# A change to a kernel

A Trainium2 kernel in raw Bass. Each change is traced through the code before it is run; then its result is given, and at the end why.

## The inputs

From the reference program:

~~~python
D_MODEL = 1024
BATCH = 1
SEQ = 256
DEPTH = 2
N_A_LAYERS = DEPTH // 2
N_B_LAYERS = DEPTH - N_A_LAYERS
D_FF = 4 * D_MODEL
NORM_EPS = 1e-6
NEG = -1e30
DIFF_HEAD_DIM = 64
DIFF_HEADS = D_MODEL // (2 * DIFF_HEAD_DIM)
Q_BLOCK = 128
REL_BUCKETS = 32
REL_MAX_DIST = 128
REL_HEADS = 2 * DIFF_HEADS
NSA_HEAD_DIM = 64
NSA_HEADS = D_MODEL // NSA_HEAD_DIM
NSA_KV_HEADS = 4
NSA_GROUP = NSA_HEADS // NSA_KV_HEADS
CMP_LEN = 32
CMP_STRIDE = 16
CMP_HIDDEN = 256
SLC_LEN = 64
SLC_TOPK = 16
SLC_FORCED_LOCAL = 2
FORCE_BONUS = 1e4
WINDOW = 512
NSA_Q_BLOCK = 32
NSA_IN_COLS = NSA_HEADS * NSA_HEAD_DIM + 3 * NSA_HEADS
KV_COLS = 6 * NSA_KV_HEADS * NSA_HEAD_DIM
N_MIXERS = 2
MLA_HEADS = 8
MLA_Q_RANK = 384
MLA_KV_RANK = 256
MLA_NOPE_DIM = 128
MLA_ROPE_DIM = 64
MLA_V_DIM = 128
ROPE_THETA = 10000.0
MOBA_HEADS = 8
MOBA_HEAD_DIM = D_MODEL // MOBA_HEADS
MOBA_BLOCK = 256
MOBA_TOP_K = 3
REL_MAX_DISTANCE = 1024
D_FF_2 = 4 * D_MODEL
RMS_EPS = 1e-6
N_MOBA_LAYERS = DEPTH // 2
def setup_inputs(seed=0):
    out = dict(first_inputs(seed))
    for name, value in second_inputs(seed + 1).items():
        if name != "x":
            out[name + "_2"] = value
    return out
def setup_inputs(seed=0):
    import zlib
    import numpy as np
    out = dict(_drawn_inputs(seed))
    spreads = {}
    factors = {'attn_norm': 4.466,
     'a_subln': 5.865,
     'kv_ada_b': 5.941,
     'kv_norm': 8.0,
     'cmp_pos': 4.32,
     'mla_q_a_norm_2': 8.0,
     'mla_q_nope_norm_2': 8.0,
     'mla_q_rope_norm_2': 8.0,
     'mla_k_nope_norm_2': 8.0,
     'mla_k_rope_norm_2': 8.0,
     'moba_q_norm_2': 8.0,
     'moba_k_norm_2': 8.0}
    for name, (base, spread) in spreads.items():
        noise = np.random.default_rng([zlib.crc32(name.encode()), seed]).standard_normal(out[name].shape)
        drawn = base * np.exp(spread * noise) if base else spread * noise
        out[name] = __import__('jax').numpy.asarray(drawn.astype(out[name].dtype))
    for name, factor in factors.items():
        out[name] = (out[name] * factor).astype(out[name].dtype)
    return out
~~~

## The kernel

This version passes the check below. Parts that the changes do not touch are left out, as marked.

~~~python
from contextlib import ExitStack
import math
import numpy as np
import concourse.bass as bass
from concourse import mybir
F32 = mybir.dt.float32
F32R = mybir.dt.float32r
I32 = mybir.dt.int32
F16 = mybir.dt.float16
BF16 = mybir.dt.bfloat16
ALU = mybir.AluOpType
ACT = mybir.ActivationFunctionType
AX = mybir.AxisListType.X
P = 128
D = 1024
T = 256
TT = T // P
KT = D // P
FF = 4 * D
W = 512
# ... lines 21 to 29 left out
NCMP = (T - 32) // 16 + 1
LAM_INIT = 0.8 - 0.6 * math.exp(-0.3 * 0)
GELU_C = math.sqrt(2.0 / math.pi)
BANKS = 4
# ... lines 34 to 46 stand in the diff
              ("subln", 1), ("qan", 3), ("kvan", 2), ("qnn", 1), ("knn", 1), ("mqn", 1), ("mkn", 1), ("fn", 8)]
def param_columns():
    col, at = {}, 0
    for name, n in PARAM_ROWS:
        col[name] = at
        at += n
    return col, at
def pow2_split(value, bits, parts):
    out = []
    for _ in range(parts - 1):
        e = math.floor(math.log2(abs(value))) if value else 0
        q = 2.0 ** (e - bits + 1)
        head = math.floor(value / q) * q
        out.append(head)
        value -= head
    return out + [value]
def weight_plan():
    plan = []
# ... lines 65 to 76 left out
    def ada(layer, cs):
        return [((f"ada{layer}", c), (f"ada{layer}", 0, c * W), KT, W, tok(KT, 0, W)) for c in cs]
# ... lines 79 to 90 left out
    def ada_part(c, k):
        return (("ada0", c), ("ada0", 0, c * W), KT, W, [((k, k + 2), (0, W))])
    def a_v(c):
        return mat("a_in", D, 3 * D, "tttttt")[4 + c][1:3] + (W, tok(KT, 0, W))
    def a_qk(h):
        return [(("a_qk", h), ("a_in", 0, h * P), KT, P, [((0, KT), (0, P)), ((0, KT), (D, D + P))])]
# ... lines 97 to 113 stand in the diff
    plan += mix(mlp("m0"), ada(0, range(10, 12)) + ada("kv", range(4)) + ada(1, range(6)))
    w_kv, b_in = mat("w_kv", D, 1536, ["f", "ft", "ft"]), mat("b_in", D, 1072, "fft")
    cmp = [(("cmp_w1", s), ("cmp_w1", s, 0), 16, 256, tok(16, 0, 256)[j:j + 1]) for j in range(4) for s in range(2)]
    q_rest = b_in[1]
    plan += ada(1, range(6, 8)) + w_kv[:2] + cmp + w_kv[2:] + b_in[:1] + b_in[2:]
    plan += [q_rest[:4] + (q_rest[4][:2],), (("b_in_end", 1),) + q_rest[1:4] + (q_rest[4][2:],)]
    b_out = mat("b_out", D, D, "tt")
    for tag, lo, hi in (("b_out", 0, 2), ("b_out_mid", 2, 3), ("b_out_end", 3, 4)):
        plan += [((tag, c[0][1]),) + c[1:4] + (c[4][lo:hi],) for c in b_out]
        plan += ada(1, range(8, 10)) if lo == 0 else []
    plan += mix(mlp("m1"), ada(1, range(10, 12)))
    plan += [(("l_in", 0), ("l_in", 0, 0), KT, 384, tok(KT, 0, 384)), (("l_in", 1), ("l_in", 0, 384), KT, 320, tok(KT, 0, 320))]
    l_uq = [(("l_uq", c), ("l_uq", 0, c * 384), 3, 384, tok(3, 0, 384)) for c in range(4)]
    l_ukv, l_o = mat("l_ukv", 256, 2048, "tttt"), mat("l_o", D, D, "tt")
    for half in range(2):
# ... lines 129 to 138 left out
def build(nc, dram, out):
    col, n_cols = param_columns()
    plan = weight_plan()
# ... lines 142 to 152 left out
    with ExitStack() as ctx:
        def sb(name, shape, dt=F32):
            return ctx.enter_context(nc.sbuf_tensor(name, shape, dt))
        sems = {}
        def sem(name):
            if name not in sems:
                sems[name] = ctx.enter_context(nc.semaphore(name))
            return sems[name]
        wring = sb("wring", [P, SLOTS, PIECE])
        x_res = sb("x_res", [P, TT, D])
        h_hi = sb("h_hi", [P, KT, T], F32R)
        h_lo = sb("h_lo", [P, KT, T], F32R)
        whi = sb("whi", [P, PIECES, PIECE], F32R)
        wlo = sb("wlo", [P, PIECES, PIECE], F32R)
        def in_turn(name, elements, others):
            with nc.sbuf_tensor(name, [P, elements], F32) as first:
# ... lines 169 to 172 left out
        qk_t = arena[:, 0:4096].rearrange("p (h c) -> p h c", c=W)
# ... lines 174 to 177 left out
        v_tok = arena[:, 4096:6144].rearrange("p (t c) -> p t c", t=TT)
# ... lines 179 to 181 left out
        xn = sb("xn", [P, TT, D])
        extra, (hk_hi, hk_lo) = in_turn("extra", 4096, [("hk_hi", [P, KT, T]), ("hk_lo", [P, KT, T])])
# ... lines 184 to 191 left out
        params = sb("params", [P, n_cols])
        mod = sb("mod", [P, 112])
        gs = sb("gs", [P, KT])
# ... lines 195 to 198 left out
        ident = sb("ident", [P, P])
# ... lines 200 to 280 left out
            return lk[:, t, h, :]
        bank = ctx.enter_context(nc.psum_tensor("bank", [P, BANKS, W], F32))
        ps_s = ctx.enter_context(nc.psum_tensor("ps_s", [P, 2, W], F32))
# ... lines 284 to 289 stand in the diff
        drained = [sem(f"drained{i}") for i in range(BANKS)]
        matvec_done = sem("matvec_done")
        mod_drained = sem("mod_drained")
# ... lines 293 to 306 left out
        uses = {}
        piece_of = {}
        n_uses = [0]
        owed = [0] * BANKS
        def bank_take(pe, key, readers=1):
            b = n_uses[0] % BANKS
            if owed[b]:
                pe.wait_ge(drained[b], owed[b])
            owed[b] += readers
            uses[key] = (b, n_uses[0] // BANKS + 1, owed[b])
            piece_of[key] = len(read_end) - 1
            n_uses[0] += 1
            return b
# ... lines 320 to 326 left out
        def keep_ahead(who, p, n=PIECES):
            while p >= 0 and next_split[who] < min(p + n, len(pieces)):
                split[who](next_split[who])
                next_split[who] += 1
        def bank_full(eng, key):
            if eng.engine in (mybir.EngineType.Activation, mybir.EngineType.DVE):
                keep_ahead("act" if eng.engine == mybir.EngineType.Activation else "dve", piece_of[key])
            b, n, _ = uses[key]
            eng.wait_ge(filled[b], n)
            return bank[:, b, :]
        def bank_emptied(eng, key):
# ... lines 338 to 344 stand in the diff
            return max(drain_order.index(ada_order[c]) for c in chunks) + 1
        early = (ada_order[8:10], [xn[:, 0, i * W:(i + 1) * W] for i in range(2)], xn[:, 1, 0:W])
        late = ada_order[22:26]
        ROOT_EIGHTH = math.sqrt(0.125)
        def ada_index(key):
            return ada_order.index(key)
        def matvec_index(key):
            return matvec_order.index(key)
        block = ctx.enter_context(nc.Block())
        @block.tensor
        def _(pe):
            def mod_columns(key):
                i = matvec_index(key)
                b = bank_take(pe, ("mod", key))
# ... lines 359 to 362 left out
                last.then_inc(filled[b], 1)
            def pool_columns(all_sums, key, total):
# ... lines 365 to 370 left out
                last.then_inc(filled[b], 1)
            def turn(name, t, src=xn, tiles=KT):
                for half in range(2):
                    key = (name, "turn", 2 * t + half)
                    b = bank_take(pe, key)
                    piece_of[key] = -1
                    for i in range(min(4, tiles - 4 * half)):
                        j = 4 * half + i
                        last = nc.tensor.transpose(bank[:, b, i * P:(i + 1) * P], src[:, t, j * P:(j + 1) * P],
                                                   ident[:, :])
                    last.then_inc(filled[b], 1)
            def keep_warm(n, to=None):
                if to is None:
# ... lines 384 to 386 left out
                    to = bank[:, b, 0:P]
                for _ in range(n):
                    nc.tensor.matmul(to, ident[:, :], ident[:, :], start=True, stop=True)
            def turn_normed(name, t, outs=1):
                if t == 0:
                    keep_warm(10)
                pe.wait_ge(sem("normed"), TT * NORMS.index(name) + t + 1)
# ... lines 394 to 415 left out
            def turned(name, t, outs=1):
                pe.wait_ge(sem(f"{name}_split"), 2 * (t + 1) * outs)
# ... lines 418 to 420 left out
            def piece_over(ins, bank_use=None):
# ... lines 422 to 425 left out
                else:
                    b, n, _ = uses[bank_use]
                    ins.then_inc(filled[b], 1)
# ... lines 429 to 435 left out
            def by_feature(key, src, n, name=None, ready=None):
                for g in range(n // T):
                    use = (name or key, g) if name else key + (g,)
# ... lines 439 to 449 left out
            def by_token(key, src, kt, readers=1, first_k=0, between=None, apart=False, step=None):
                uses_ = [key + ("tok", t) for t in range(TT)]
                banks = [bank_take(pe, use, readers) for use in uses_]
                p0 = len(read_end)
                def part(t, p):
# ... lines 455 to 488 left out
            def gate_rows(name, first):
                pe.wait_ge(mod_drained, drained_by(first // 4, first // 4 + 1))
                for g in range(2):
                    b = bank_take(pe, (name, "gate", g))
                    for j in range(4):
                        c = first + 4 * g + j
                        last = nc.tensor.matmul(bank[:, b, j * P:(j + 1) * P], mod[:, c:c + 1].to_broadcast([P, P]),
                                                ident[:, :], start=True, stop=True)
                    last.then_inc(filled[b], 1)
# ... lines 498 to 565 left out
            def late_rows(i, k0=0, k1=KT):
# ... lines 567 to 570 left out
                for k in range(k0, k1):
# ... lines 572 to 577 left out
                    if k % 2:
                        freed[load] = (sem("late_half"), i + 1) if k < 4 else (filled[b], uses["late_rows", i][1])
                    if k == 3:
                        last.then_inc(sem("late_half"), 1)
                if k1 == KT:
                    last.then_inc(filled[b], 1)
            def late_columns(i):
# ... lines 585 to 589 left out
                last.then_inc(filled[b], 1)
            def lookup(s):
# ... lines 592 to 597 left out
                last.then_inc(filled[b], 1)
            def mlp(tag, ada=(), before_last=None, beside=None, inside=None):
                ada = list(ada)
                wait = token_split if tag in LAZY else half_split
                y = [ps_s[:, 0, :], ps_s[:, 1, :], ps_p[:, 0, :], ps_p[:, 1, :]]
                def up(c):
                    by_feature((f"{tag}_w1", c), (h_hi, h_lo), W, ready=(lambda k: wait(tag, k)) if c == 0 else None)
# ... lines 605 to 610 left out
                def down(c):
# ... lines 612 to 631 left out
                    read_end.append((sem("mlp_y"), 4 * int(tag[1]) + 4))
# ... lines 633 to 647 left out
            def ada_rows(i):
                key = ("ada0", opening[i])
                for k in range(KT):
                    load = load_of[key, k - k % 2, 0]
                    if k % 2 == 0:
                        load_wait(pe, load)
                    r = 32 * (k % 4)
                    last = nc.tensor.matmul(early_banks[i][r:r + 32, :], c_pad[:, k, :], loaded(load)[:, k % 2, :],
                                            start=(k < 4), stop=(k >= 4), skip_group_check=True)
                    if k == 3:
                        last.then_inc(sem("early_half"), 1)
                last.then_inc(sem("early_rows"), 1)
                for k in range(0, KT, 2):
                    freed[load_of[key, k, 0]] = (sem("early_half" if k < 4 else "early_rows"), i + 1)
            def ada_columns(i):
                pe.wait_ge(sem("early_sums"), i + 1)
                for j in range(4):
# ... lines 665 to 686 stand in the diff
                p = piece_wait()
                wh, wl = piece_view(whi, p), piece_view(wlo, p)
                k0, k1 = pieces[p][1]
                for t in range(TT):
                    for k in range(k0, k1):
                        at = (slice(None), k, slice(t * P, (t + 1) * P))
                        last = product(bank[:, banks[t], 0:W], (src[0][at], src[1][at]),
                                       (wh[:, k - k0, :], wl[:, k - k0, :]), k == 0, k == KT - 1)
                    if end:
                        piece_of[key + ("tok", t)] = p - 3
# ... lines 697 to 702 stand in the diff
                for k in range(KT):
                    last = product(bank[:, b, i * T:(i + 1) * T], (wh[:, k, :], wl[:, k, :]),
                                   (h_hi[:, k, :], h_lo[:, k, :]), k == 0, k == KT - 1)
                piece_over(last, ("a_qk", head) if i else None)
                piece_of["a_qk", head] = p
            def out_end(key, src, banks, name=None):
                for t in range(TT):
                    for c in range(2):
                        use = (key, c, "tok", t)
# ... lines 712 to 714 left out
                        for k in range(k0, k1):
                            at = (slice(None), k, slice(t * P, (t + 1) * P))
# ... lines 717 to 721 left out
                        else:
                            last.then_inc(filled[banks[c][0]], 1)
# ... lines 724 to 749 left out
            def diff_mix(u):
# ... lines 751 to 758 left out
                p_, v_ = pt[:, u % 2, :], v_tok[:, :, u * P:(u + 1) * P]
                nc.tensor.matmul(o[:, 0:P], p_[:, 0:P], v_[:, 0, :], start=True, stop=True)
                nc.tensor.matmul(o[:, P:T], p_[:, P:2 * P], v_[:, 0, :], start=True, stop=False)
                nc.tensor.matmul(o[:, P:T], p_[:, 2 * P:3 * P], v_[:, 1, :], start=False, stop=True).then_inc(
                    filled[uses["diff_o", u][0]] if u < 6 else sem("diff_mixed"), 1)
            def diff_back(u):
# ... lines 765 to 768 left out
                if u:
                    pe.wait_ge(sem("diff_low"), u)
                for t in range(TT):
# ... lines 772 to 798 stand in the diff
                    diff_mix(slot_head(s - 2))
                if s in MOD_SLOTS:
                    mod_columns(matvec_order[MOD_SLOTS.index(s)])
                if s == 7:
                    gate_rows("a0", 16)
            pe.wait_ge(matvec_done, 4)
            pool_columns([acc[:, 0, :]] + early[1], "early_mod", 2)
            out_banks = [token_banks(("a_out", 0))]
            pe.wait_ge(sem("diff_low"), 4)
            token_piece(("a_out", 0), out_banks[0], out_of, False)
            diff_turns(6)
            diff_scores(7)
            token_piece(("a_out", 0), out_banks[0], out_of, False)
# ... lines 812 to 814 left out
            token_piece(("a_out", 0), out_banks[0], out_of, False)
            diff_turns(7)
            out_banks.append(token_banks(("a_out", 1)))
            token_piece(("a_out", 1), out_banks[1], out_of, False)
# ... lines 819 to 871 left out
            def cmp_scores(half):
# ... lines 873 to 875 left out
                banks = [bank_take(pe, ("cmp_scores", half, m)) for m in range(2)]
                for t in range(TT):
                    for j in range(4):
                        for m in range(2):
# ... lines 880 to 884 left out
                            if t == TT - 1 and j == 3:
                                last.then_inc(filled[banks[m]], 1)
            def cmp_turn(half):
# ... lines 888 to 893 left out
                last.then_inc(filled[b], 1)
# ... lines 895 to 1272 left out
        def whole(g, o):
            if o:
                return arena[:, g * W:(g + 1) * W].rearrange("p (i t) -> p i t", t=P)
            return xn[:, g // 2, (g % 2) * W:(g % 2 + 1) * W].rearrange("p (i t) -> p i t", t=P)
        def tile_part(g, n):
            return slice(None), slice(4 * (g % 2), 4 * (g % 2) + n), slice((g // 2) * P, (g // 2 + 1) * P)
        rstd_at = {}
        @block.vector
        def _(dve):
            done = sem("dve_done")
            n_done = [0]
            def link(ins):
                ins.then_inc(done, 1)
                n_done[0] += 1
            def settle():
                dve.wait_ge(done, n_done[0])
# ... lines 1289 to 1301 left out
            def matvec(key, k0=0, k1=KT):
                i = matvec_index(key)
                a = acc[:, i % 3, :]
                for k in range(k0, k1):
                    load = load_of[key, k - k % 2, 0]
                    w = loaded(load)[:, k % 2, :]
                    if k % 2 == 0:
                        load_wait(dve, load)
                    settle()
                    if k == 0:
                        ins = v.tensor_scalar(a, w, c_col[:, 0:1], None, ALU.mult)
                    else:
                        ins = v.scalar_tensor_tensor(a, w, c_col[:, k:k + 1], a, ALU.mult, ALU.add)
                    if k < KT - 1:
                        link(ins)
                        if k % 2:
                            freed[load] = (done, n_done[0])
                if k1 == KT:
                    ins.then_inc(matvec_done, 1)
                    freed[load] = (matvec_done, i + 1)
# ... lines 1322 to 1350 left out
                                ALU.mult).then_inc(sem("gains_ready"), 1)
            def split_turned(name, t, outs, tiles=KT):
                for g in (2 * t, 2 * t + 1):
                    n = min(4, tiles - 4 * (g % 2))
                    for o, (hi, lo, gn, sh) in enumerate(outs):
                        f = whole(g, o)[:, 0:n, :]
                        part = tile_part(g, n)
                        if g % 2 == 0:
                            src = bank_full(dve, (name, "turn", g))
                            if gn is None:
                                ins = [v.tensor_copy(f, src[:, 0:n * P].rearrange("p (i t) -> p i t", t=P))]
                            else:
                                ins = [v.tensor_scalar(f[:, i, :], src[:, i * P:(i + 1) * P], gn[:, i:i + 1],
                                                       sh[:, i:i + 1] if sh is not None else None, ALU.mult,
                                                       *([ALU.add] if sh is not None else []))
                                       for i in range(n)]
                            for i in ins[:-1]:
                                link(i)
                            if o == len(outs) - 1:
                                ins[-1].then_inc(drained[uses[(name, "turn", g)][0]], 1)
                                bank_emptied(dve, (name, "turn", g))
                            else:
                                link(ins[-1])
                            settle()
                            link(v.tensor_copy(hi[part], f))
                            settle()
                        else:
                            dve.wait_ge(sem(f"{name}_high"), t * len(outs) + o + 1)
                        v.tensor_tensor(lo[part], f, hi[part].bitcast(F32), ALU.subtract).then_inc(
                            sem(f"{name}_split"), 1)
            def split_even(name, t, outs):
                for o, (hi, lo, gn, sh) in enumerate(outs):
                    f = whole(2 * t, o)
                    part = tile_part(2 * t, 4)
# ... lines 1385 to 1397 left out
            def split_odd(name, t, outs):
                for o, (hi, lo, gn, sh) in enumerate(outs):
                    part = tile_part(2 * t + 1, 4)
# ... lines 1401 to 1408 left out
            def scaled_even(name, t, out, o=0):
                hi, lo, gn, sh = out
                f, part = whole(2 * t, o), tile_part(2 * t, 4)
# ... lines 1412 to 1419 left out
            def scaled_odd(name, t, out, o=0):
                hi, lo, _, _ = out
                part = tile_part(2 * t + 1, 4)
# ... lines 1423 to 1432 left out
                dve.wait_ge(sem("gains_ready"), gains)
# ... lines 1434 to 1491 left out
            def mlp(tag, ada=(), other=None, last=None):
                ada = list(ada)
# ... lines 1494 to 1547 left out
            def gate(name):
                for g in range(2):
                    src = bank_full(dve, (name, "gate", g))
                    v.tensor_copy(gate_row[:, g * W:(g + 1) * W], src).then_inc(drained[uses[(name, "gate", g)][0]], 1)
# ... lines 1552 to 1628 left out
            v.tensor_copy(c_pad[:, :, 0], c_col[:, :]).then_inc(sem("c_ready"), 1)
            for t in range(TT):
                at = rstd(1, D, ("a0", t))
                rstd_wait()
                v.tensor_scalar(xn[:, t, :], x_res[:, t, :], rs[:, at:at + 1], None, ALU.mult).then_inc(sem("normed"), 1)
# ... lines 1634 to 1638 left out
            v.tensor_reduce(lam[:, 1:2], lam_in[:, 2, :], AX, ALU.add).then_inc(sem("lam_dots"), 1)
            def opening_drain(i):
                c = opening[i]
                first = col["ada_b0"] + 4 * c
# ... lines 1643 to 1665 stand in the diff
            link(v.tensor_scalar(lam[:, 3:4], lam[:, 2:3], LAM_INIT, None, ALU.subtract))
            def diff_scores(u):
                dve.wait_ge(sem("diff_scored"), u + 1)
                for m in range(2):
                    if u:
                        dve.wait_ge(sem("diff_exped"), 4 * u - 2 + 2 * m)
                    for t in range(TT):
                        lo, hi = (0, P) if t == 0 else (P, STRIP)
                        v.tensor_tensor_reduce(sc[:, m, lo:hi], ps_s[:, m, lo:hi], bias1_v[:, 2 * u + m, T - (hi - lo):T],
# ... lines 1675 to 1689 left out
            def diff_even(u):
# ... lines 1691 to 1694 left out
                src = bank_full(dve, ("diff_o", u)) if u < 6 else ps_s[:, u - 6, :]
# ... lines 1696 to 1698 left out
                    if t == 0:
                        link(ins)
                ins.then_inc(drained[uses["diff_o", u][0]] if u < 6 else sem("diff_evened"), 1)
            def diff_low(u):
# ... lines 1703 to 1726 stand in the diff
                if slot_head(s - 3) is not None:
                    diff_low(slot_head(s - 3))
                if s in MOD_SLOTS:
# ... lines 1730 to 1736 stand in the diff
            diff_even(5)
            keep_ahead("dve", p + 1)
            diff_combine(7)
# ... lines 1740 to 1748 left out
            gain(gs, "mn0", 32)
# ... lines 1750 to 1762 left out
            dve.wait_ge(sem("gains_ready"), 4)
# ... lines 1764 to 1769 left out
            def late_drain(i):
# ... lines 1771 to 1773 left out
                v.tensor_tensor(mod[:, 4 * (22 + i):4 * (23 + i)], src[:, 0:4], params[:, at:at + 4],
                                ALU.add).then_inc(drained[uses[key][0]], 1)
                bank_emptied(dve, key)
                v.memset(stat[:, 1:2], 0.0).then_inc(mod_drained, 1)
            v.memset(blocks[:, :, :, :, NCMP:16].rearrange("p s l g n -> p (s l) (g n)"), 0.0)
            for s in range(2):
# ... lines 1780 to 1790 left out
                v.memset(stat[:, 0:1], 0.0).then_inc(drained[uses[("w_kv", 0, s)][0]], 1)
# ... lines 1792 to 1801 left out
            x0, arg, part = gel[:, 0, :], gel[:, 1, :], gel[:, 2, :]
            v.tensor_copy(x0, src).then_inc(drained[uses["cmp_hidden"][0]], 1)
# ... lines 1804 to 1810 left out
            v.tensor_tensor(arg, arg, part, ALU.mult).then_inc(sem("gelu_arg"), 1)
# ... lines 1812 to 1817 left out
            v.tensor_tensor(part, x0, part, ALU.mult).then_inc(sem("cmp_act"), 1)
# ... lines 1819 to 1822 left out
            v.tensor_copy(k_cmp[:, :, 0:16], src[:, 0:64].rearrange("p (g n) -> p g n", n=16)).then_inc(
                drained[uses["k_cmp"][0]], 1)
            src = bank_full(dve, "v_cmp")
            v.tensor_copy(v_cmp, src[:, 0:256].rearrange("p (g c) -> p g c", g=4)).then_inc(drained[uses["v_cmp"][0]], 1)
# ... lines 1827 to 1835 left out
            def cmp_centre(half):
                for m in range(2):
                    key = ("cmp_scores", half, m)
                    src = bank_full(dve, key)[:, 0:128].rearrange("p (t j n) -> p t j n", t=TT, n=16)
                    v.tensor_tensor(s_cmp[:, :, 8 * half + m:8 * half + 8:2, 0:NCMP], src[:, :, :, 0:NCMP],
                                    cmask[:, 0, :, :].unsqueeze(2).to_broadcast([P, TT, 4, NCMP]),
                                    ALU.add).then_inc(drained[uses[key][0]], 1)
# ... lines 1843 to 1969 left out
            def bias_steps(j):
# ... lines 1971 to 1978 left out
                if j % 8 == 5 and 0 <= j // 8 - 2 < LOOKUPS:
                    s = j // 8 - 2
                    src = bank_full(dve, ("bias2", s)).rearrange("p (m k h) -> p k h m", k=4, h=8)
                    to = bias2.rearrange("p h (k c) -> p k h c", k=4)[:, :, :, 16 * s:16 * s + 16]
# ... lines 1983 to 2216 left out
        def _(act):
# ... lines 2218 to 2221 left out
            a.dma_start(params[:, :], dram["params"]).then_inc(sem("param_in"), 16)
            for t in range(TT):
                a.dma_start(x_res[:, t, :], dram["x"][0, t * P:(t + 1) * P, :]).then_inc(sem("x_in"), 16)
            a.dma_start(ident[:, :], dram["ident"]).then_inc(sem("ident_in"), 16)
# ... lines 2226 to 2257 left out
            def split_high(p):
# ... lines 2259 to 2261 left out
                a.activation(piece_view(whi, p), raw_view(p), ACT.Copy).then_inc(hi_ready, 1)
# ... lines 2263 to 2267 left out
            def split_turned(name, t, outs, tiles=KT):
                g = 2 * t + 1
                n = tiles - 4
                for o, (hi, lo, gn, sh) in enumerate(outs):
                    f = whole(g, o)[:, 0:n, :]
                    src = bank_full(act, (name, "turn", g))
                    if gn is None:
                        ins = [a.activation(f, src[:, 0:n * P].rearrange("p (i t) -> p i t", t=P), ACT.Copy)]
                    elif sh is None:
                        ins = [a.activation(f[:, i, :], src[:, i * P:(i + 1) * P], ACT.Identity,
                                            scale=gn[:, 4 + i:5 + i]) for i in range(n)]
                    else:
                        ins = [a.activation(f[:, i, :], src[:, i * P:(i + 1) * P], ACT.Identity,
                                            scale=gn[:, 4 + i:5 + i], bias=sh[:, 4 + i:5 + i]) for i in range(n)]
                    if o == len(outs) - 1:
                        ins[-1].then_inc(drained[uses[(name, "turn", g)][0]], 1)
                        bank_emptied(act, (name, "turn", g))
                    else:
                        ins[-1].then_inc(sem("act_done"), 1)
                        n_act[0] += 1
                        act.wait_ge(sem("act_done"), n_act[0])
                    a.activation(hi[tile_part(g, n)], f, ACT.Copy).then_inc(sem(f"{name}_high"), 1)
            n_act = [0]
            def half_squares(name, t, n, junk):
# ... lines 2292 to 2296 left out
                part = arena[:, junk + (2 * t + n) * W:junk + (2 * t + n + 1) * W]
# ... lines 2298 to 2300 left out
            def scaled_odd(name, t, out, o=0):
                hi, _, gn, sh = out
                f, part = whole(2 * t + 1, o), tile_part(2 * t + 1, 4)
                act.wait_ge(sem("scaled_turned"), 4 * FAST.index(name) + 2 * t + 2)
                for i in range(4):
                    ins = a.activation(f[:, i, :], x_turned[t][1][:, i * P:(i + 1) * P], ACT.Identity,
                                       scale=gn[:, 4 + i:5 + i], bias=sh[:, 4 + i:5 + i])
                ins.then_inc(sem("act_done"), 1)
                n_act[0] += 1
                act.wait_ge(sem("act_done"), n_act[0])
                a.activation(hi[part], f, ACT.Copy).then_inc(sem(f"{name}_high"), 1)
            def scaled_norm(name, out, gains, junk, early, last, beside=None):
# ... lines 2313 to 2316 left out
                act.wait_ge(sem("gains_ready"), gains)
# ... lines 2318 to 2324 left out
            def drain(key, dst, cols, scale=None, func=ACT.Copy):
                src = bank_full(act, key)
                if scale is None:
                    ins = a.activation(dst, src[:, cols[0]:cols[1]], func)
                else:
                    ins = a.activation(dst, src[:, cols[0]:cols[1]], ACT.Copy if isinstance(scale, float) else ACT.Identity,
                                       scale=scale)
                ins.then_inc(drained[uses[key][0]], 1)
            def attention(name, units, pairs):
# ... lines 2334 to 2344 left out
                def copy(v_):
# ... lines 2346 to 2348 left out
                    a.activation(pt[:, v_ % 2, :], ps_p[:, v_ % 2, 0:STRIP], ACT.Copy).then_inc(copied, 1)
# ... lines 2350 to 2362 left out
            def mlp(tag):
                for b in range(2 * FF // W):
# ... lines 2365 to 2368 left out
                    a.activation(hidden[:, b % 3, :], src, ACT.Relu).then_inc(drained[uses[key][0]], 1)
                    bank_emptied(act, key)
                    c, half = b // 2, b % 2
                    if c >= 2:
                        act.wait_ge(*read_end[first_piece[(f"{tag}_w2", c - 2)] + 3])
                    a.activation(g_hi[:, c % 2, 2 * half:2 * half + 2, :],
# ... lines 2375 to 2392 stand in the diff
                    bank_full(act, ("diff_o", u - 2))
                a.activation(pt[:, u % 2, :], ps_p[:, 0, 0:STRIP], ACT.Copy).then_inc(sem("diff_copied"), 1)
            def diff_exps(u):
                if u >= 2:
                    act.wait_ge(sem("diff_turned"), u - 1)
                for m in range(2):
                    for t in range(TT):
                        lo, hi = (0, P) if t == 0 else (P, STRIP)
                        act.wait_ge(sem("diff_maxed"), 4 * u + 2 * m + t + 1)
                        a.activation(ex[:, 2 * (u % 2) + m, lo:hi], sc[:, m, lo:hi], ACT.Exp, scale=-1.0,
                                     bias=nmax[:, 2 * u + m, t:t + 1],
                                     accum_out=rsum[:, 2 * u + m, t:t + 1]).then_inc(sem("diff_exped"), 1)
            def diff_squares(u):
                if u < 6:
                    o = bank_full(act, ("diff_o", u))
                else:
                    act.wait_ge(sem("diff_mixed"), u - 5)
                    o = ps_s[:, u - 6, :]
# ... lines 2411 to 2413 left out
                a.activation(o_square, o[:, 0:P], ACT.Square, scale=rinv[:, 2 * u, 0:1],
                             accum_out=ss[:, at:at + 1]).then_inc(sem("diff_squared"), 1)
                act.wait_ge(sem("diff_squared"), u + 1)
                a.activation(o_square, o[:, P:T], ACT.Square, scale=rinv[:, 2 * u, 1:2],
                             accum_out=ss[:, at + 1:at + 2]).then_inc(ss_ready, 1)
            def diff_high(u):
# ... lines 2420 to 2430 stand in the diff
                    diff_copy(slot_head(s - 2))
# ... lines 2432 to 2447 stand in the diff
            keep_ahead("act", p + 1)
            diff_high(5)
            diff_squares(6)
# ... lines 2451 to 2458 left out
            scaled_norm("m0", (h_hi, h_lo, gs, mod[:, 24:32]), 2, 4096, last - 2, last)
            mlp("m0")
            def late_sums(i):
                key = ("late_rows", i)
                a.activation(row_sums[i], bank_full(act, key), ACT.Copy).then_inc(drained[uses[key][0]], 1)
# ... lines 2464 to 2467 left out
            def nsa_kv(w):
# ... lines 2469 to 2475 left out
                ins.then_inc(drained[uses[(name, 0)][0]], 1)
                for t in range(TT):
                    drain(("w_kv", 1 + w, "tok", t), v_nsa[:, w, t, :], (0, 256))
            def q_drain(i):
                drain(("q", i), q_t[:, 2 * i:2 * i + 2, :].rearrange("p j t -> p (j t)"), (0, W), 0.125)
# ... lines 2481 to 2484 left out
            def cmp_copy(half):
                drain(("cmp_turn", half), pt_cmp[:, 2 * half:2 * half + 2, :].rearrange("p g t -> p (g t)"), (0, W))
            def nsa_exps(b, m):
                if b >= 2:
                    act.wait_ge(sem("nsa_turned"), 2 * b - 3 + m)
                for t in range(TT):
# ... lines 2491 to 2493 left out
                    a.activation(ex[:, 2 * (b % 2) + m, lo:hi], sc[:, m, lo:hi], ACT.Exp, scale=-1.0,
                                 bias=nmax[:, i, t:t + 1], accum_out=rsum[:, i, t:t + 1]).then_inc(sem("nsa_exped"), 1)
            def nsa_copy(b):
# ... lines 2497 to 2499 left out
                a.activation(pt_nsa[b % 2][:, 1, :], ps_p[:, 0, 0:STRIP], ACT.Copy).then_inc(sem("nsa_copied_odd"), 1)
            def nsa_high(j):
                act.wait_ge(sem("nsa_mixed"), 2 * j + 2)
                a.activation(o_hi[:, j, :], ps_p[:, 1, 0:T], ACT.Copy).then_inc(sem("nsa_high"), 1)
            nsa_kv(0)
            act.wait_ge(sem("gelu_arg"), 1)
            a.activation(gel[:, 2, :], gel[:, 1, :], ACT.Exp, scale=-2.0 * GELU_C).then_inc(sem("gelu_exp"), 1)
# ... lines 2507 to 2509 left out
            a.activation(cmp_hid[:, :, 0:P], src[:, 0:256].rearrange("p (i c) -> p i c", i=2), ACT.Copy).then_inc(
                drained[uses["cmp_hid"][0]], 1)
            q_drain(0)
            q_drain(1)
            for t in range(TT):
                src = bank_full(act, ("b_in", 2, "tok", t))
                a.activation(gates[:, t, :], src[:, 0:48], ACT.Exp, scale=-1.0).then_inc(
                    drained[uses[("b_in", 2, "tok", t)][0]], 1)
# ... lines 2518 to 2557 left out
            a.activation(stat[:, 16:17], params[:, 0:1], ACT.Copy, scale=0.0).then_inc(sem("abs_ready"), 1)
# ... lines 2559 to 2625 left out
            def latent_high(what):
                first, n = (0, 3) if what == "q" else (3, 2)
                for t in range(TT):
                    src = bank_full(act, ("lat", what, t))
                    for i in range(n):
                        ins = a.activation(h_hi[:, first + i, t * P:(t + 1) * P], src[:, i * P:(i + 1) * P], ACT.Identity,
                                           scale=lat_gain[:, first + i:first + i + 1])
# ... lines 2633 to 2731 left out
            def moba_square(what, half):
                c = {"q": 0, "k": 2}[what] + half
                to = xn if what == "q" else o_tok
# ... lines 2735 to 2781 left out
        def _(pool):
# ... lines 2783 to 2787 left out
            def roots(k):
# ... lines 2789 to 2794 left out
                elif eps:
                    pool.wait_ge(sem(f"{eps}_eps"), 1)
                    for t in range(TT):
                        part = slice(at + t * width // TT, at + (t + 1) * width // TT)
# ... lines 2799 to 2842 left out
                    pool.wait_ge(sem("a0_split"), 4)
# ... lines 2844 to 2941 left out
~~~

## The check

Each version is built for the chip and then run in the instruction-level simulator with its race detector on. The run must end, and the outputs must be finite and agree with the reference within bounds. A version can fail by a data race, a semaphore race, a deadlock, NaN or inf, wrong values, a read of memory that it has not written, or a refusal by the build. The simulator fills memory that was never written with NaN and refuses most reads of bytes that still belong to an earlier tile.

## Change 1, to the kernel above

~~~diff
--- before.py
+++ after.py
@@ -34,13 +34,12 @@
 TWO_PI = 2.0 * math.pi
 STRIP = 3 * P
 ATT = 4
-HEAD_OF_SLOT = (0, 1, 2, 3, None, 4, 5, 6, 7)
-MOD_SLOTS = (1, 4, 5)
+MOD_SLOTS = (2, 4, 6)
 O_ORDER = (0, 2, 4, 1, 3, 5)
 def slot_head(s):
-    return HEAD_OF_SLOT[s] if 0 <= s < len(HEAD_OF_SLOT) else None
+    return s if 0 <= s < 8 else None
 def slot_piece(s):
-    return 4 + 2 * s + (2 if s > 4 else 0)
+    return 8 + 2 * s
 PARAM_ROWS = [("c", 8), ("ada_b0", 48), ("ada_b1", 48), ("kv_b", 16),
               ("an0", 8), ("an1", 8), ("mn0", 8), ("mn1", 8), ("kvn", 8),
               ("an2_0", 8), ("an2_1", 8), ("mn2_0", 8), ("mn2_1", 8),
@@ -97,17 +96,16 @@
     def a_v_part(c, j):
         name, kt, w, parts = a_v(c)
         return (("a_v", c), name, kt, w, parts[j:j + 1])
-    plan += ada(0, (2, 3, 0, 1))
-    plan += [a_v_part(0, 0), a_v_part(0, 1), ada_part(4, 0), a_v_part(0, 2), ada_part(4, 2), a_v_part(0, 3),
-             ada_part(4, 4), ada_part(8, 0), ada_part(4, 6)]
-    for h in range(4):
-        plan += a_qk(h) + [ada_part(6, 2 * h), ada_part(*((8, 2 + 2 * h) if h < 3 else (9, 0)))]
-    for j in range(4):
-        plan += [a_v_part(1, j), ada_part(5, 2 * j)]
-    for h in range(4, 8):
-        plan += a_qk(h) + [ada_part(7, 2 * h - 8)]
-        if h < 7:
+    plan += ada(0, (2, 0)) + [a_v_part(0, 0), a_v_part(0, 1)] + ada(0, (3,)) + [a_v_part(1, 0)] + ada(0, (1,))
+    plan += [a_v_part(1, 1)] + [a_v_part(c, j) for c in range(2) for j in (2, 3)]
+    for h in range(8):
+        plan += a_qk(h)
+        if h == 0:
+            plan += ada(0, (8,))
+        if 3 <= h < 7:
             plan += [ada_part(9, 2 * h - 6)]
+        c, k = (4, 6, 5, 7)[h // 2], 4 * (h % 2)
+        plan += [ada_part(c, k), ada_part(c, k + 2)]
     a_out = mat("a_out", D, D, "tt")
     plan += [c[:4] + (c[4][:3],) for c in a_out]
     plan += [(("a_out_end", i),) + c[1:4] + (c[4][3:],) for i, c in enumerate(a_out)]
@@ -284,6 +282,7 @@
         ps_p = ctx.enter_context(nc.psum_tensor("ps_p", [P, 2, W], F32))
         dist_scratch = nc.dram_tensor("dist_scratch", [STRIP, P], F16, kind="Internal").ap()
         x_turned = [[ps_s[:, 0, :], ps_s[:, 1, :]], [ps_p[:, 0, :], ps_p[:, 1, :]]]
+        odd_turned = [ps_s[:, 0, :], ps_s[:, 1, :]]
         early_banks = [ps_s[:, 0, :], ps_s[:, 1, :], ps_p[:, 0, :], ps_p[:, 1, :]]
         load_in = [sem(f"load_in{i}") for i in range(SLOTS)]
         filled = [sem(f"filled{i}") for i in range(BANKS)]
@@ -338,7 +337,7 @@
             b, _, n = uses[key]
             eng.wait_ge(drained[b], n)
         ada_order = [("ada0", c) for c in range(12)] + [("adakv", c) for c in range(4)] + [("ada1", c) for c in range(12)]
-        opening = (2, 3, 0, 1)
+        opening = (2, 0, 3, 1)
         matvec_order = [ada_order[c] for c in (4, 6, 5, 7)] + ada_order[10:22] + ada_order[26:28]
         drain_order = [ada_order[c] for c in opening + (4, 6, 5, 7, 8, 9)] + ada_order[10:]
         def drained_by(*chunks):
@@ -665,22 +664,19 @@
                     last = nc.tensor.matmul(early_banks[i][:, j:j + 1], early_sums[i][:, j * P:(j + 1) * P],
                                             ones[:, 0:1], start=True, stop=True)
                 last.then_inc(sem("early_columns"), 1)
-            pe.wait_ge(sem("c_ready"), 1)
-            ada_rows(0)
-            ada_rows(1)
-            ada_columns(0)
-            pe.wait_ge(sem("ident_in"), 16)
-            for t in range(TT):
-                pe.wait_ge(sem("normed"), t + 1)
-                turn("a0", t)
-            ada_columns(1)
-            ada_rows(2)
-            ada_columns(2)
-            ada_rows(3)
-            ada_columns(3)
-            h = (h_hi, h_lo)
-            out_of = (hk_hi, hk_lo)
-            turned("a0", TT - 1)
+            def turn_opening(half):
+                for t in range(TT):
+                    if half == 0:
+                        pe.wait_ge(sem("normed"), t + 1)
+                        use = ("a0", "turn", 2 * t)
+                        to = bank[:, bank_take(pe, use), :]
+                        piece_of[use] = -1
+                    else:
+                        to = odd_turned[t]
+                    for i in range(4):
+                        j = 4 * half + i
+                        last = nc.tensor.transpose(to[:, i * P:(i + 1) * P], xn[:, t, j * P:(j + 1) * P], ident[:, :])
+                    last.then_inc(filled[uses["a0", "turn", 2 * t][0]] if half == 0 else sem("odd_turned"), 1)
             def token_banks(key):
                 return [bank_take(pe, key + ("tok", t)) for t in range(TT)]
             def token_piece(key, banks, src, end):
@@ -697,6 +693,32 @@
                         if t == 0:
                             last.then_inc(filled[banks[0]], 1)
                 piece_over(last, key + ("tok", 1) if end else None)
+            h = (h_hi, h_lo)
+            out_of = (hk_hi, hk_lo)
+            pe.wait_ge(sem("c_ready"), 1)
+            ada_rows(0)
+            pe.wait_ge(sem("ident_in"), 16)
+            turn_opening(0)
+            ada_columns(0)
+            ada_rows(1)
+            ada_columns(1)
+            v_banks = [token_banks(("a_v", 0))]
+            pe.wait_ge(sem("a0_split"), 2)
+            token_piece(("a_v", 0), v_banks[0], h, False)
+            ada_rows(2)
+            token_piece(("a_v", 0), v_banks[0], h, False)
+            ada_columns(2)
+            pe.wait_ge(mod_drained, 2)
+            turn_opening(1)
+            v_banks.append(token_banks(("a_v", 1)))
+            token_piece(("a_v", 1), v_banks[1], h, False)
+            ada_rows(3)
+            ada_columns(3)
+            token_piece(("a_v", 1), v_banks[1], h, False)
+            pe.wait_ge(sem("a0_split"), 4)
+            for c in range(2):
+                for j in (2, 3):
+                    token_piece(("a_v", c), v_banks[c], h, j == 3)
             def qk_piece(head, b, i):
                 p = piece_wait()
                 wh, wl = piece_view(whi, p), piece_view(wlo, p)
@@ -772,27 +794,14 @@
                     last = nc.tensor.transpose(ps_p[:, 1, t * P:(t + 1) * P], o_even[:, u % 2, t * P:(t + 1) * P],
                                                ident[:, :])
                 last.then_inc(sem("diff_backed"), 1)
-            banks = token_banks(("a_v", 0))
-            for j in range(4):
-                token_piece(("a_v", 0), banks, h, j == 3)
-            for s in range(9):
-                head = HEAD_OF_SLOT[s]
-                if head is None:
-                    banks = token_banks(("a_v", 1))
-                    for j in range(2):
-                        token_piece(("a_v", 1), banks, h, False)
-                else:
-                    b = bank_take(pe, ("a_qk", head))
-                    qk_piece(head, b, 0)
+            for s in range(8):
+                b = bank_take(pe, ("a_qk", s))
+                qk_piece(s, b, 0)
                 if slot_head(s - 2) is not None:
                     diff_turns(slot_head(s - 2))
                 if slot_head(s - 1) is not None:
                     diff_scores(slot_head(s - 1))
-                if head is None:
-                    for j in range(2):
-                        token_piece(("a_v", 1), banks, h, j == 1)
-                else:
-                    qk_piece(head, b, 1)
+                qk_piece(s, b, 1)
                 if slot_head(s - 3) is not None:
                     diff_back(slot_head(s - 3))
                 if slot_head(s - 2) is not None:
@@ -1643,23 +1652,32 @@
                 dve.wait_ge(sem("early_columns"), i + 1)
                 v.tensor_tensor(mod[:, 4 * c:4 * c + 4], early_banks[i][:, 0:4], params[:, first:first + 4],
                                 ALU.add).then_inc(mod_drained, 1)
+            def opening_gain(half):
+                at = slice(4 * half, 4 * half + 4)
+                link(v.tensor_scalar(gs[:, at], mod[:, 8 + 4 * half:12 + 4 * half], 1.0, None, ALU.add))
+                settle()
+                return v.tensor_tensor(gs[:, at], gs[:, at], params[:, col["an0"] + 4 * half:col["an0"] + 4 * half + 4],
+                                       ALU.mult)
             opening_drain(0)
+            dve.wait_ge(mod_drained, 1)
+            link(opening_gain(0))
+            keep_ahead("dve", 0, 1)
             opening_drain(1)
             dve.wait_ge(mod_drained, 2)
-            link(v.tensor_scalar(gs[:, :], mod[:, 8:16], 1.0, None, ALU.add))
             settle()
-            v.tensor_tensor(gs[:, :], gs[:, :], params[:, col["an0"]:col["an0"] + KT], ALU.mult).then_inc(
-                sem("gains_ready"), 1)
-            opening_drain(2)
-            dve.wait_ge(sem("gains_ready"), 1)
-            dve.wait_ge(mod_drained, 3)
             outs = [(h_hi, h_lo, gs, mod[:, 0:8])]
             for t in range(TT):
                 split_even("a0", t, outs)
+            keep_ahead("dve", 1, 1)
+            opening_drain(2)
+            dve.wait_ge(mod_drained, 3)
+            opening_gain(1).then_inc(sem("gains_ready"), 1)
+            keep_ahead("dve", 2, 1)
             opening_drain(3)
+            keep_ahead("dve", 3, 1)
             for t in range(TT):
                 split_odd("a0", t, outs)
-                keep_ahead("dve", t, 1)
+            keep_ahead("dve", 3, 2)
             dve.wait_ge(sem("lam_exp"), 1)
             link(v.tensor_tensor(lam[:, 2:3], lam[:, 5:6], lam[:, 4:5], ALU.subtract))
             settle()
@@ -1703,24 +1721,17 @@
                 dve.wait_ge(sem("diff_high"), u + 1)
                 v.scalar_tensor_tensor(hk_lo[:, u, :], ps_p[:, 1, 0:T], stat[:, 8:9], hk_hi[:, u, :].bitcast(F32),
                                        ALU.mult, ALU.subtract).then_inc(sem("diff_low"), 1)
-            for j in range(4):
-                matvec(matvec_order[0], 2 * j, 2 * j + 2)
-                keep_ahead("dve", j)
+            keep_ahead("dve", 3)
             dve.wait_ge(sem("bias_in"), 16)
-            for s in range(9):
-                head = HEAD_OF_SLOT[s]
+            for s in range(8):
                 p = slot_piece(s)
                 keep_ahead("dve", p)
                 if slot_head(s - 1) is not None:
                     diff_scores(slot_head(s - 1))
                 if slot_head(s - 3) is not None:
                     diff_even(slot_head(s - 3))
-                if head is None:
-                    for j in range(4):
-                        matvec(matvec_order[2], 2 * j, 2 * j + 2)
-                        keep_ahead("dve", p + j)
-                else:
-                    matvec(matvec_order[1 if head < 4 else 3], 2 * (head % 4), 2 * (head % 4) + 2)
+                for k in (4 * (s % 2), 4 * (s % 2) + 2):
+                    matvec(matvec_order[s // 2], k, k + 2)
                     keep_ahead("dve", p + 1)
                 if slot_head(s - 1) is not None:
                     diff_combine(slot_head(s - 1))
@@ -1730,7 +1741,7 @@
                     mod_drain(matvec_order[MOD_SLOTS.index(s)])
                 if s == 7:
                     gate("a0")
-            p = slot_piece(9)
+            p = slot_piece(8)
             keep_ahead("dve", p)
             pool_drain("early_mod", 7, 3, "ada_b0", 28)
             diff_scores(7)
@@ -2375,18 +2386,34 @@
                                  hidden[:, b % 3, :].rearrange("p (i t) -> p i t", t=T),
                                  ACT.Square).then_inc(sem("mlp_ghi"), 1)
                 keep_ahead("act", first_piece[(f"{tag}_w2", 7)])
-            for c in range(4):
+            def opening_sums(c):
                 act.wait_ge(sem("early_rows"), c + 1)
                 a.activation(early_sums[c], early_banks[c], ACT.Copy).then_inc(sem("early_sums"), 1)
+            opening_sums(0)
+            keep_ahead("act", 0, 1)
+            opening_sums(1)
+            keep_ahead("act", 1, 1)
+            opening_sums(2)
+            keep_ahead("act", 2, 1)
             act.wait_ge(sem("lam_dots"), 1)
             a.activation(lam[:, 4:6], lam[:, 0:2], ACT.Exp).then_inc(sem("lam_exp"), 1)
             a.activation(stat[:, 8:9], params[:, col["subln"]:col["subln"] + 1], ACT.Copy,
                          scale=1.0 - LAM_INIT).then_inc(sem("subln_ready"), 1)
+            opening_sums(3)
+            keep_ahead("act", 3, 1)
             act.wait_ge(sem("gains_ready"), 1)
             act.wait_ge(mod_drained, 4)
             for t in range(TT):
-                split_turned("a0", t, [(h_hi, h_lo, gs, mod[:, 0:8])])
-                keep_ahead("act", t, 1)
+                f, part = whole(2 * t + 1, 0), tile_part(2 * t + 1, 4)
+                act.wait_ge(sem("odd_turned"), t + 1)
+                for i in range(4):
+                    ins = a.activation(f[:, i, :], odd_turned[t][:, i * P:(i + 1) * P], ACT.Identity,
+                                       scale=gs[:, 4 + i:5 + i], bias=mod[:, 4 + i:5 + i])
+                ins.then_inc(sem("act_done"), 1)
+                n_act[0] += 1
+                act.wait_ge(sem("act_done"), n_act[0])
+                a.activation(h_hi[part], f, ACT.Copy).then_inc(sem("a0_high"), 1)
+            keep_ahead("act", 3)
             def diff_copy(u):
                 act.wait_ge(sem("diff_turned"), u + 1)
                 if u >= 2:
@@ -2420,11 +2447,11 @@
                 act.wait_ge(sem("diff_backed"), u + 1)
                 a.activation(hk_hi[:, u, :], ps_p[:, 1, 0:T], ACT.Identity, scale=stat[:, 8:9]).then_inc(
                     sem("diff_high"), 1)
-            for t in range(TT):
-                drain(("a_v", 0, "tok", t), v_tok[:, t, 0:W], (0, W))
+            for c in range(2):
+                for t in range(TT):
+                    drain(("a_v", c, "tok", t), v_tok[:, t, c * W:(c + 1) * W], (0, W))
             act.wait_ge(sem("subln_ready"), 1)
-            for s in range(9):
-                head = HEAD_OF_SLOT[s]
+            for s in range(8):
                 p = slot_piece(s)
                 keep_ahead("act", p)
                 if slot_head(s - 2) is not None:
@@ -2432,16 +2459,12 @@
                 if slot_head(s - 1) is not None:
                     diff_exps(slot_head(s - 1))
                 keep_ahead("act", p + 1)
-                if head is None:
-                    for t in range(TT):
-                        drain(("a_v", 1, "tok", t), v_tok[:, t, W:2 * W], (0, W))
-                else:
-                    drain(("a_qk", head), qk_t[:, head, :], (0, W), ROOT_EIGHTH)
+                drain(("a_qk", s), qk_t[:, s, :], (0, W), ROOT_EIGHTH)
                 if slot_head(s - 3) is not None:
                     diff_high(slot_head(s - 3))
                 if slot_head(s - 2) is not None:
                     diff_squares(slot_head(s - 2))
-            p = slot_piece(9)
+            p = slot_piece(8)
             keep_ahead("act", p)
             diff_copy(6)
             diff_exps(7)
~~~

### Trace

1. Hunks in order.
 - Constants: `HEAD_OF_SLOT` goes, 8 slots replace 9, `MOD_SLOTS = (2, 4, 6)`, `slot_piece(s) = 8 + 2*s`.
 - Plan: the load order of ada chunks 0-9, `a_v` and `a_qk`.
 - `odd_turned` names `ps_s` banks 0 and 1, also `early_banks[0]` and `[1]`.
 - `opening` becomes (2, 0, 3, 1).
 - PE opening: even halves turn into ring banks, odd halves into `ps_s`, with a new semaphore `odd_turned`; `a_v` 0 and 1 are computed up front.
 - PE slot loop: 8 trips, no `a_v` inside.
 - DVE opening: `opening_gain(half)` on `gs`, `mod`; slot loop with two matvec steps per trip.
 - ACT opening: `opening_sums`, direct odd split, both `a_v` drains before the slots.

2. Piece order against PE order. The plan lists `a_v` pieces (0,0), (0,1), (1,0), (1,1), (0,2), (0,3), (1,2), (1,3). PE calls `token_piece` for 0, 0, 1, 1, then `for c in range(2): for j in (2, 3)`. The two lists agree, and eight pieces precede head 0, which matches `8 + 2 * s`.

3. Gains. `opening_drain(0)` fills mod[8:12], drain 1 mod[0:4], drain 2 mod[12:16], drain 3 mod[4:8]. `opening_gain(0)` reads mod[8:12] after `dve.wait_ge(mod_drained, 1)`; `opening_gain(1)` reads mod[12:16] after 3. ACT reads gs[4:8] and mod[4:8] after `gains_ready` 1 and `mod_drained` 4. Every value is written before it is read.

4. Does the odd turn overwrite sums still being read in `ps_s`? `pe.wait_ge(mod_drained, 2)` stands before `turn_opening(1)`. Drains 0 and 1 are the last reads of `early_banks[0]` and `[1]`, and ACT's reads came earlier, through `early_sums`. The wait covers both banks. On the other side, PE's next `ps_s` write is `diff_scores(0)`, after `a0_split` 4, which follows `a0_high`, which follows ACT's reads through `act_done`.

5. `whole(g, 0)` writes into `xn` itself. The even split writes xn[:, t, 0:512] while the later odd turn reads xn[:, t, 512:1024]; the bytes are disjoint. ACT writes the odd half after `odd_turned` t+1.

6. Opening cycle check. DVE `keep_ahead("dve", 0, 1)` needs ACT's piece 0, which follows `opening_sums(0)`. PE's first `a_v` piece needs `a0_split` 2, given by `split_even`, after drain 1, after ACT's `opening_sums(1)`. Piece 1 is split before drain 2, piece 2 after it, piece 3 after drain 3; PE consumes them in that order. No cycle shows in the opening. The body of `split_even` is left out.

7. Matvec and mod slots. `matvec_order[s // 2]` finishes at s = 1, 3, 5, 7. `MOD_SLOTS` drains at s = 2, 4, 6 take chunks 4, 6, 5, so `mod_drained` reaches 7; `gate_rows("a0", 16)` at s = 7 waits for chunks 4 and 5, index 6 plus 1 = 7. Matvec 3 reuses `acc` 0 from s = 6, after its drain at s = 2. These hold. The load ring could also stall, but the value of `SLOTS` is left out.

8. Bank rotation. `bank_take` gives b = n_uses % 4 and waits `drained[b]` for all that is owed. In the old order the takes were: turns n = 0-3, a_v0 4, 5; qk0 6; qk1 7, mod 8; qk2 9, o0 10; qk3 11, o1 12; a_v1 13, 14, o2 15, mod 16; qk4 17, o3 18, mod 19; qk5 20; qk6 21, o4 22, gate 23, 24; qk7 25, o5 26; early_mod 27; a_out0 28, 29. There o5 sits in bank 2, and a_out0 takes banks 0 and 1.

9. The new order: turns 0, 1; a_v0 2, 3; a_v1 4, 5; qk0 6; qk1 7; qk2 8, o0 9, mod 10; qk3 11, o1 12; qk4 13, o2 14, mod 15; qk5 16, o3 17; qk6 18, o4 19, mod 20; qk7 21, o5 22, gate 23, 24; early_mod 25; a_out0 26, 27. Now o5 is 22 % 4 = 2 and the first a_out0 bank is 26 % 4 = 2. Inside the loop, qk6 (18, bank 2) needs o2 drained, which DVE does at s = 5, and qk7 (21, bank 1) needs o3, drained at s = 6. Those have no cycle.

10. Who drains o5? `diff_even(u)` ends with `ins.then_inc(drained[uses["diff_o", u][0]] if u < 6 ...)`. In the DVE loop, s = 7 does `diff_even(slot_head(4))`, that is 4. After the loop DVE runs `pool_drain("early_mod", ...)`, `diff_scores(7)`, then `diff_even(5)`. `diff_scores(7)` begins with `dve.wait_ge(sem("diff_scored"), u + 1)`, a wait for 8.

11. PE after the loop runs `pool_columns(..., "early_mod", 2)`, then `out_banks = [token_banks(("a_out", 0))]`, `token_piece`, `diff_turns(6)`, and only then `diff_scores(7)`. Its take of bank 2 waits `drained[2]` up to and including o5. So PE waits for DVE's `diff_even(5)`, DVE waits in `diff_scores(7)` for PE's eighth scores, and PE issues those after the blocked take. Both queues are in order, so neither can pass. The Trainium skill's debugging page puts unsatisfiable semaphore waits first among the causes of a kernel-level hang.

12. Could another increment release it? The loop calls `diff_scores` on PE for heads 0-6 only, and DVE consumed them one per head, so `diff_scored` should stand at 7. `drained[2]` gets one count per use, and o5's comes from `diff_even(5)`; ACT's `diff_squares` increments `ss_ready` instead. The line where `diff_o` takes its bank is left out (751 to 758, at the top of `diff_mix`); the printed line there uses `uses["diff_o", u]`, and a take in `diff_turns` gives the same number. Only a take in another head's turn would change it.

13. Weighing. The opening rewrite is ordered by its waits, with `pe.wait_ge(mod_drained, 2)` closing the riskiest reuse. The changed count of bank takes, however, puts a_out0 on the bank of head 5's output, and PE and DVE then wait on each other. That does not depend on timing. The forecast is a deadlock after the slot loop, before any output; what leaves doubt is the unprinted take.

Verdict before the run: it deadlocks (chance of passing: 9 in 100).

### Result

The version deadlocked.

~~~text
DeadlockException: Deadlock detected!
simulate(): machine quiescent with 17 timeline(s) still parked — deadlock:
  core 0 I-12729: parked on SemWait { wait: SyncWait { sync_type: semaphore, id: 137, ant_name: Some("diff_turned"), wait_mode: sem_ge_imm, wait_value: Some(7), wait_reg: None }, receive_overhead_ns: 4 }
  core 0 I-15065: parked on SemWait { wait: SyncWait { sync_type: semaphore, id: 124, ant_name: Some("ss_ready"), wait_mode: sem_ge_imm, wait_value: Some(9), wait_reg: None }, receive_overhead_ns: 35 }
  core 0 I-15458: parked on SemWait { wait: SyncWait { sync_type: semaphore, id: 121, ant_name: Some("lo_ready"), wait_mode: sem_ge_imm, wait_value: Some(30), wait_reg: None }, receive_overhead_ns: 0 }
[cut]
~~~

## Trying a fix

Steps 10 and 11 found this fault. `diff_turned` at 7 is ACT's `diff_copy(6)`, starved because PE's `diff_turns(6)` sits behind the blocked bank 2 take. The `ss_ready` 9 and `lo_ready` 30 waits are likely downstream. The message is cut before any PE or DVE line.

~~~diff
--- before.py
+++ after.py
@@ -1745,6 +1745,6 @@
             keep_ahead("dve", p)
             pool_drain("early_mod", 7, 3, "ada_b0", 28)
+            diff_even(5)
             diff_scores(7)
-            diff_even(5)
             keep_ahead("dve", p + 1)
             diff_combine(7)
~~~

`diff_even(5)` needs head 5's output and likely its root, both produced from slot 7 work, so it can free bank 2 before DVE waits for `diff_scored` 8. PE then takes uses 26 and 27 and reaches `diff_turns(6)` and `diff_scores(7)`. No count changes. The risk is an unprinted dependence of `diff_even` or `diff_combine(7)` on the old order, or a race in later code that the deadlock hid. These weigh less than the closed cycle. Chance of passing: 80 in 100.

The patched version passed the check.

The pass confirms that with `diff_even(5)` ahead of `diff_scores(7)` the loop of waits is gone and the deadlock hid no second fault that the check finds; the patched version was not run on a chip. It cures the fault and adds no wait. It gives up the scores-before-even order of the slot trips at this one spot. What `diff_even` needs rests on left-out lines, as the try says.

## Why change 1 failed

The rule comes from the code: `bank_take` rotates through four banks and waits for every reader owed on the one it takes, so a drain must not stand behind a wait for work that the taker issues later.

Before the change, head 5's output was use 26 in bank 2, while the first `a_out` pair was uses 28 and 29 in banks 0 and 1. PE therefore reached its eighth scores without needing `diff_even(5)`. A chip would hang too: the waits sit on in-order queues (not run).

The trace in hindsight. Steps 8 to 11 hold and decided it.

Step 12 left open where `diff_o` takes its bank. The pass does not settle that, but a take in `diff_turns` or in `diff_mix` gives the same number, so the repair does not depend on it. The opening's order in steps 4 to 6, partly resting on the unseen `split_even` body, is unchanged in the patched version, which settles it for the check. Step 7's doubt about `SLOTS` is settled the same way.

To carry over. When a change reorders, adds or removes takes from a rotating bank counter, renumber the takes that follow, also those after the loop. For each reused bank, check that the drain it waits for does not stand behind a wait on something the taker issues later.
